# A change to a kernel

A Trainium2 kernel in raw Bass. Each change is traced through the code before it is run; then its result is given, and at the end why.

## The inputs

From the reference program:

~~~python
D_MODEL = 1024
BATCH = 1
SEQ = 1024
DEPTH = 1
N_MEM = 256
D_MIX = D_MODEL
POOL_WIDTH = D_MIX // 4
POOL_WINDOWS = (2, 4, 8, 16)
POOL_GROUP = POOL_WIDTH // 4
CONV_WIDTH = D_MIX // 4
CONV_KSIZE = 31
NSA_WIDTH = D_MIX - POOL_WIDTH - CONV_WIDTH
HEAD_DIM = 64
N_HEADS = NSA_WIDTH // HEAD_DIM
N_KV = 2
Q_PER_KV = N_HEADS // N_KV
KV_WIDTH = N_KV * HEAD_DIM
CMP_LEN = 32
CMP_STRIDE = 16
CMP_HIDDEN = 256
SEL_BLOCK = 64
N_SELECT = 16
WINDOW = 512
Q_BLOCK = 128
N_BRANCH = 3
N_BUCKETS = 32
MAX_EXACT = 16
MAX_DISTANCE = 128
XA_HEADS = 4
XA_HEAD_DIM = D_MODEL // XA_HEADS
D_FF = 4 * D_MODEL
EPS = 1e-6
NEG_INF = -1e30
FORCE = 1e30
IN_SPLITS = (POOL_WIDTH, 2 * CONV_WIDTH, NSA_WIDTH, 6 * KV_WIDTH, N_HEADS * N_BRANCH)
D_IN = POOL_WIDTH + 2 * CONV_WIDTH + NSA_WIDTH + 6 * KV_WIDTH + N_HEADS * N_BRANCH
kernel_name = 'hybrid_pool_conformer_nsa_decoder'
~~~

The reference program's inputs, by name, type and shape:

~~~text
x: float32 [1, 1024, 1024]
mem: float32 [1, 256, 1024]
rel_bias: float32 [32, 8]
mix_pre_g: float32 [1, 1024]
mix_post_g: float32 [1, 1024]
w_in: float32 [1, 1024, 2072]
pool_w: float32 [1, 4, 64, 64]
pool_scale: float32 [1, 256]
conv_w: float32 [1, 31, 256]
conv_b: float32 [1, 256]
conv_ln_g: float32 [1, 256]
conv_ln_b: float32 [1, 256]
conv_pw: float32 [1, 256, 256]
cmp_k_pos: float32 [1, 32, 64]
cmp_k_w1: float32 [1, 2048, 256]
cmp_k_w2: float32 [1, 256, 64]
cmp_v_pos: float32 [1, 32, 64]
cmp_v_w1: float32 [1, 2048, 256]
cmp_v_w2: float32 [1, 256, 64]
w_out: float32 [1, 1024, 1024]
xa_pre_g: float32 [1, 1024]
xa_post_g: float32 [1, 1024]
mem_g: float32 [1, 1024]
xa_wq: float32 [1, 1024, 1024]
xa_wk: float32 [1, 1024, 1024]
xa_wv: float32 [1, 1024, 1024]
xa_wo: float32 [1, 1024, 1024]
mlp_pre_g: float32 [1, 1024]
mlp_post_g: float32 [1, 1024]
mlp_w1: float32 [1, 1024, 4096]
mlp_w2: float32 [1, 4096, 1024]
~~~

## The kernel

This version passes the check below. Parts that the changes do not touch are left out, as marked.

~~~python
import math
import numpy as np
import concourse.bass as bass
from concourse import mybir
F32 = mybir.dt.float32
F32R = mybir.dt.float32r
BF16 = mybir.dt.bfloat16
ALU = mybir.AluOpType
ACT = mybir.ActivationFunctionType
AX = mybir.AxisListType
P = 128
SEQ, D = 1024, 1024
NT, KC = SEQ // P, D // P
MEM = 256
MT = MEM // P
HALF = 512
HD = 64
NH, NKV, QPK = 8, 2, 4
NCMP, CMP_STRIDE, CMP_LEN = 63, 16, 32
CPAD = 64
WIDE = 2 * P
KCW = CPAD * (NKV - 1) + WIDE
WIN_TILES = 512 // P
NEAR = 2 * P
TAPS = 31
CMP_HID = 256
XH = 4
FF = 4096
GROUP = 4
NGROUP = FF // P // GROUP
NBUCKET, MAX_EXACT, MAX_DIST = 32, 16, 128
NEG = -1e30
EPS = 1e-6
DMIN = -(CMP_STRIDE * (CPAD - 1) + CMP_LEN - 1)
ND = 992 - DMIN + 1
ZC = 120
OHR = 97
SM = {}
_at = 0
for _n, _w in (("conv_w", 2 * TAPS), ("conv_b", 2), ("ln_g", 2), ("ln_b", 2), ("pool_scale", 2),
               ("pos_k", 16), ("pos_v", 16), ("inv_win", 2), ("inv16", 32), ("valid", 1), ("eps", 1)):
    SM[_n] = (_at, _at + _w)
    _at += _w
SMW = _at
T_MEM = [("wk", m) for m in range(8)] + [("wv", m) for m in range(8)]
T_IN = [("in", m) for m in (2, 4, 3, 5, 0, 1, 13, 15, 16, 10, 11, 12, 14, 6, 7, 8, 9)]
TOK = (13, 15, 16)
T_Q = [("wq", m) for m in range(8)]
PIECES = T_MEM + T_IN + [("wout", k) for k in range(8)] + T_Q + [("wo", k) for k in range(8)]
N_IN = len(T_MEM)
N_OUT = N_IN + len(T_IN)
N_Q = N_OUT + 8
N_O = N_Q + 8
N_MLP = N_O + 8
J_Q = len(T_MEM) + len(T_IN)
J_MLP = J_Q + 8
POOL_STEPS = 24
CONV_PLAN = [0, 4, 9, 9, 9, 17, 25, 31, 37, 42, 45, 48, 52, 56, 60, 62]
def hybrid_layer(nc, a):
    def at(name, shape, dt, kb):
        return nc.alloc_sbuf_tensor_at(name, shape, dt, offset=BASE + int(kb * 1024))
    BASE = -(-nc.sbuf_base // 32) * 32
# ... lines 63 to 87 left out
    cm = [at("cm_k", [P, 16, NKV, NCMP], F32, 184), at("cm_v", [P, 16, NKV, NCMP], F32, 192)]
    ctmp = at("ctmp", [P, SEQ], F32, 176)
    cln = at("cln", [P, SEQ], F32, 180)
    tn = at("tn", [P, NH, NEAR], F32, 136)
    tc = at("tc", [P, NH, ZC], F32, 144)
# ... lines 93 to 111 left out
    acc = at("acc", [P, NT, D], F32, 64)
    hid_h = at("hid_h", [P, GROUP, SEQ], F32R, 96)
    hid_l = at("hid_l", [P, GROUP, SEQ], F32R, 112)
    w2_h = at("w2_h", [P, GROUP, D], F32R, 128)
    w2_l = at("w2_l", [P, GROUP, D], F32R, 144)
    rl = [at(f"rl{s}", [P, SEQ], F32, 160 + 4 * s) for s in range(2)]
    gain_f = at("gain_f", [P, D], F32, 168)
    junk_f = at("junk_f", [P, D], F32, 172)
    res_f = [at(f"res_f{s}", [P, D], F32, 176 + 4 * s) for s in range(2)]
    upd_f = [at(f"upd_f{s}", [P, D], F32, 160 + 4 * s) for s in range(2)]
    wraw = [at(f"wraw{s}", [P, D], F32, 176 + 4 * s) for s in range(2)]
    tw_h = [at(f"tw_h{s}", [P, KC, P], F32R, 184 + 8 * s) for s in range(2)]
    tw_l = [at(f"tw_l{s}", [P, KC, P], F32R, 188 + 8 * s) for s in range(2)]
    ident = at("ident", [P, P], F32, 200)
    ones = at("ones", [P, P], F32, 200.5)
    sm = at("sm", [P, SMW], F32, 201)
    gates = at("gates", [P, NT, 24], F32, 202)
    o_b = at("o_b", [HD, HALF], F32, 202.75)
    o_sum = at("o_sum", [P, 2, P], F32, 175)
    cw2k = at("cw2k", [P, 2, 2, HD], F32, 202.75)
    hid_c = at("hid_c", [P, 2, NKV * NCMP], F32, 203.75)
    kc_h = at("kc_h", [P, KCW], F32R, 192)
    kc_l = at("kc_l", [P, KCW], F32R, 193.25)
    vc = at("vc", [P, NKV, 2 * HD], F32R, 204.75)
    cw2v = at("cw2v", [P, 2, HD], F32, 206.25)
    half_neg = at("half_neg", [P, 16], F32, 206.75)
    ss = at("ss", [P, 10], F32, 206.875)
    rstd = at("rstd", [P, 10], F32, 206.9375)
    mx = at("mx", [P, 3], F32, 207)
    nmx = at("nmx", [P, 2, 2], F32, 207.0625)
    sums = at("sums", [P, 2, QPK, 3], F32, 205.75)
    rsum = at("rsum", [P, 2, QPK, 3], F32, 205.875)
    xs = at("xs", [P, 3, XH], F32, 207.3125)
    t16 = at("t16", [P, 16], F32, 207.375)
    ssb = at("ssb", [P, 2, 2], F32, 207.5)
    rsb = at("rsb", [P, 2, 2], F32, 207.5625)
    pw = at("pw", [P, 2, P], F32, 203.75)
    cpw = at("cpw", [P, 2, CMP_HID], F32, 44)
    oh = at("oh", [OHR, ND], BF16, 12)
    rb = at("rb", [3 * NBUCKET, NH], F32, 207.625)
    rb1 = at("rb1", [3 * NBUCKET, NH], F32, 207.65625)
    rb2 = at("rb2", [3 * NBUCKET, NH], F32, 207.6875)
    rhm = at("rhm", [3 * NBUCKET, 2, NH], BF16, 207.71875)
    relb = at("relb", [OHR, NH], BF16, 207.75)
    from contextlib import ExitStack
    ctx = ExitStack()
    with ctx:
        ps = ctx.enter_context(nc.psum_tensor("ps", [P, 8, HALF], F32))
        def sem(name):
            return ctx.enter_context(nc.semaphore(name))
        def pair(j):
            return ps[:, 2 * j:2 * j + 2, :].rearrange("p a b -> p (a b)")
        def smc(name, j=0, rows=slice(0, P)):
            return sm[rows, SM[name][0] + j:SM[name][0] + j + 1]
        raw_in = [sem("raw_in0"), sem("raw_in1")]
        wh_done, wl_done = sem("wh_done"), sem("wl_done")
        const_in, store0 = sem("const_in"), sem("store0")
        x_ld, mem_ld = [sem("x_ld0"), sem("x_ld1")], [sem("mem_ld0"), sem("mem_ld1")]
        ph_in, oh_in, wm_in, kv_in = sem("ph_in"), sem("oh_in"), sem("wm_in"), sem("kv_in")
        ss_n, rs_n, hn_n, tr_n, hh_n, hl_n, msq = (sem(n) for n in ("ss_n", "rs_n", "hn_n", "tr_n", "hh_n", "hl_n", "msq"))
        consts_set = sem("consts_set")
        gemm, ev_act, ev_dve, tok_tr, tok_ev = (sem(n) for n in ("gemm", "ev_act", "ev_dve", "tok_tr", "tok_ev"))
        sig_step, pool_step, conv_step = sem("sig_step"), sem("pool_step"), sem("conv_step")
        end = {n: sem("end_" + n) for n in ("pe", "act", "dve", "pool")}
        fb = {n: sem("fb_" + n) for n in (
            "rb", "relb", "tab", "tab_ev", "pool", "pool_h", "pool_l", "cm", "hid", "gelu", "kc", "kc_h", "kc_l",
            "vc", "vc_ev", "mean", "dev", "sq", "var", "var_ev", "sd", "z", "silu", "pw", "pw_h", "pw_l", "chain")}
        at_ = {n: sem("at_" + n) for n in (
            "qk", "chain", "max", "exp", "rs", "pn", "tr", "v_h", "v_l", "pt_h", "pt_l", "pv", "o_b", "o_sum", "o_h", "o_l")}
        bo = [{n: sem(f"bo{s}_" + n) for n in (
            "mm", "ss", "rs", "up", "x", "ss2", "rs2", "hn", "tr", "hh", "hl", "res0", "res1", "gain", "st0", "st1",
            "sq", "psq")}
            for s in range(2)]
        xa = {n: sem("xa_" + n) for n in ("q_ev", "s", "max", "exp", "pn", "tr", "pt", "pv", "oh", "ol", "chain")}
        ml = {n: sem("ml_" + n) for n in ("up", "relu", "sq", "hh", "hl", "dn", "acc", "ss", "rs", "y", "gain", "res0",
                                          "res1", "st0", "st1", "fin", "psq")}
        x_t = a["x"].rearrange("(t p) d -> t p d", p=P)
        x1_t = a["x1"].rearrange("(t p) d -> t p d", p=P)
        x2_t = a["x2"].rearrange("(t p) d -> t p d", p=P)
        out_t = a["out"].rearrange("(t p) d -> t p d", p=P)
        mem_t = a["mem"].rearrange("(t p) d -> t p d", p=P)
        def w_dram(name, c):
            if name in ("wout", "wo"):
                return a[name][c * P:(c + 1) * P, :]
            return a[name][c].rearrange("p k n -> p (k n)")
        def t_index(n):
            if n < N_OUT:
                return n
            return J_Q + n - N_Q if N_Q <= n < N_O else None
        def w_dest(n):
            j = t_index(n)
            if j is None:
                k = PIECES[n][1]
                return wb_h[:, k, :], wb_l[:, k, :]
            return (tw_h[j % 2][:, :, :].rearrange("p k n -> p (k n)"),
                    tw_l[j % 2][:, :, :].rearrange("p k n -> p (k n)"))
        READS = [PIECES[j][0] == "in" and PIECES[j][1] in (10, 11, 12, 14, 6, 7, 8, 9) for j in range(N_OUT)]
        def dve_reads(j):
            return sum(READS[:j + 1])
        TOK_AT = [j for j in range(N_OUT) if (8 <= j < N_IN) or (j >= N_IN and PIECES[j][1] in TOK)]
        SUB = [(i, g, kind) for i in range(NT) for g in range(NKV) for kind in (0, 1)]
        def tiles_of(s):
            i, _, kind = SUB[s]
            return i + 1 if kind == 0 else min(WIN_TILES + 1, i + 1) + 1
        def attention_order():
            n = len(SUB)
            out = [("row", 0, r) for r in range(QPK)]
            for s in range(n):
                tiles = tiles_of(s)
                before = [r * max(0, tiles - 2) // 3 for r in range(QPK)] if s + 1 < n else []
                for t in range(tiles + 1):
                    out += [("row", s + 1, r) for r, u in enumerate(before) if u == t]
                    if t < tiles:
                        out.append(("tile", s, t))
            return out
        ORDER = attention_order()
        TAKE, FINISH = {}, {}
        for _u in range(1, len(SUB) // 2):
            _tiles = [e for e in ORDER if e[0] == "tile" and e[1] >= 2 * _u]
            TAKE[_tiles[2]] = FINISH[_tiles[3]] = _u - 1
        TILE0 = [sum(tiles_of(s) for s in range(k)) for k in range(len(SUB) + 1)]
        def width(i, kind):
            return P * (i + 1) if kind == 0 else P * min(WIN_TILES + 1, i + 1)
        def row_at(i, kind):
            w = width(i, kind)
            return HALF - WIDE if w == 5 * P else (HALF if kind == 1 else 0)
        block = ctx.enter_context(nc.Block())
        @block.sync
        def _(sp):
            for n in range(N_MLP):
                if n == N_OUT:
                    sp.wait_ge(end["pe"], 3)
                if n >= 2:
                    sp.wait_ge(wl_done, n - 1)
                sp.dma_start(wraw[n % 2][:, :], w_dram(*PIECES[n])).then_inc(raw_in[n % 2], 16)
            def mlp_piece(g, c, w):
                n = N_MLP + c
                sp.wait_ge(wl_done, g * 8 + (n - 1))
                sp.dma_start(wraw[n % 2][:, :], w).then_inc(raw_in[n % 2], 16)
            with sp.Fori(0, NGROUP) as g:
                for c in range(GROUP):
                    mlp_piece(g, c, a["w1"][bass.ds(g * GROUP + c, 1)].rearrange("a p k n -> p (a k n)"))
                for c in range(GROUP):
                    mlp_piece(g, GROUP + c, a["w2"][bass.ds(g * GROUP + c, 1)].rearrange("a p n -> p (a n)"))
        @block.gpsimd
        def _(pool):
            pool.dma_start(gain_m[:, :], a["mem_g"].partition_broadcast(P)).then_inc(const_in, 16)
            pool.dma_start(gain_x[:, :], a["mix_pre_g"].partition_broadcast(P)).then_inc(const_in, 16)
            pool.dma_start(ident[:, :], a["ident"]).then_inc(const_in, 16)
            pool.dma_start(sm[:, :], a["small"]).then_inc(const_in, 16)
            pool.dma_start(pw[:, :, :], a["pool_w"]).then_inc(const_in, 16)
            for s in range(2):
                pool.dma_start(cw2k[:, :, s, :], a["cmp_k_w2"].rearrange("(t p) n -> p t n", p=P)).then_inc(const_in, 16)
            pool.dma_start(cw2v[:, :, :], a["cmp_v_w2"].rearrange("(t p) n -> p t n", p=P)).then_inc(const_in, 16)
            for s in range(3):
                pool.dma_start(rb[32 * s:32 * s + 32, :], a["rel_bias"]).then_inc(const_in, 16)
            pool.memset(half_neg[:, :], -0.5).then_inc(consts_set, 1)
            pool.memset(ones[:, :], 1.0 / 256).then_inc(consts_set, 1)
            pool.wait_ge(consts_set, 2)
            def inv_rms(src, dst, ready, chain, n, done):
                pool.wait_ge(ready[0], ready[1])
                pool.tensor_scalar(src, src, 1.0 / D, EPS, ALU.mult, ALU.add).then_inc(chain, 1)
                pool.wait_ge(chain, n)
                pool.tensor_tensor(dst, src, half_neg[:, 0:1], ALU.pow).then_inc(done, 1)
            for u in range(MT + NT):
                inv_rms(ss[:, u:u + 1], rstd[:, u:u + 1], (ss_n, u + 1), msq, u + 1, rs_n)
                if u + 2 < MT + NT:
                    pool.wait_ge(hn_n, u + 1)
                    pool.dma_start(x_in[u % 2][:, :], x_t[u + 2 - MT]).then_inc(x_ld[u % 2], 16)
            pool.wait_ge(ev_act, 8)
            pool.wait_ge(tok_ev, 8)
            pool.dma_start(a["kmd"], km0[:, :, :]).then_inc(store0, 16)
            pool.dma_start(a["vmd"], vm0[:, :, :]).then_inc(store0, 16)
            pool.wait_ge(store0, 32)
            pool.wait_ge(end["pe"], 1)
            pool.dma_start(oh[:, :], a["onehot"]).then_inc(oh_in, 16)
            pool.dma_start(cw1[0][:, :, :], a["cmp_k_w1"].rearrange("(j p) n -> p j n", p=P)).then_inc(ph_in, 16)
            pool.dma_start(cw1[1][:, :, :], a["cmp_v_w1"].rearrange("(j p) n -> p j n", p=P)).then_inc(ph_in, 16)
            pool.dma_start(cpw[:, :, :], a["conv_pw"].rearrange("(t p) n -> p t n", p=P)).then_inc(ph_in, 16)
            pool.wait_ge(fb["var_ev"], 1)
            pool.tensor_tensor(ctmp[:, :], cln[:, :], half_neg[:, 0:1].to_broadcast([P, SEQ]), ALU.pow).then_inc(fb["sd"], 1)
            pool.wait_ge(fb["hid"], 2)
            pool.dma_start(wm[:, :], a["winmask"]).then_inc(wm_in, 16)
            for what, s, r in ORDER:
                if what == "row":
                    i, g, kind = SUB[s]
                    h, w = QPK * g + r, width(i, kind)
                    c = rsum[:, kind, r, :]
                    pool.wait_ge(at_["rs"], s * QPK + r + 1)
                    if kind == 0:
                        pool.tensor_scalar(p_sel[:, r, 0:w], p_sel[:, r, 0:w], c[:, 1:2], gates[:, i, 3 * h + 1:3 * h + 2],
                                           ALU.mult, ALU.mult).then_inc(at_["pn"], 1)
                    else:
                        pool.tensor_scalar(p_win[:, r, 0:w], p_win[:, r, 0:w], c[:, 2:3], gates[:, i, 3 * h + 2:3 * h + 3],
                                           ALU.mult, ALU.mult)
                        cc = p_win[:, r, 5 * P:5 * P + CPAD]
                        pool.tensor_scalar(cc, cc, c[:, 0:1], gates[:, i, 3 * h:3 * h + 1], ALU.mult, ALU.mult)\
                            .then_inc(at_["pn"], 1)
            def block_out(s, src, dst, last_phase):
                b = bo[s]
                for n in ("pe", "act", "dve"):
                    pool.wait_ge(end[n], last_phase)
                pool.dma_start(gain_post[:, :], a[("mix_post_g", "xa_post_g")[s]].partition_broadcast(P)).then_inc(b["gain"], 16)
                pool.dma_start(gain_pre[:, :], a[("xa_pre_g", "mlp_pre_g")[s]].partition_broadcast(P)).then_inc(b["gain"], 16)
                for t in range(2):
                    pool.dma_start(res[t][:, :], src[t]).then_inc(b[f"res{t}"], 16)
                for t in range(NT):
                    inv_rms(ssb[:, 0, t % 2:t % 2 + 1], rsb[:, 0, t % 2:t % 2 + 1], (b["ss"], t + 1), b["sq"], 2 * t + 1, b["rs"])
                    inv_rms(ssb[:, 1, t % 2:t % 2 + 1], rsb[:, 1, t % 2:t % 2 + 1], (b["ss2"], t + 1), b["sq"], 2 * t + 2, b["rs2"])
                    pool.dma_start(dst[t], upd[t % 2][:, :]).then_inc(b[f"st{t % 2}"], 16)
                    if t + 2 < NT:
                        pool.dma_start(res[t % 2][:, :], src[t + 2]).then_inc(b[f"res{t % 2}"], 16)
                for t in range(2):
                    pool.wait_ge(b[f"st{t}"], 16 * (NT // 2))
            block_out(0, x_t, x1_t, 3)
            for n in ("pe", "act", "dve"):
                pool.wait_ge(end[n], 4)
            pool.dma_start(km[:, :, :], a["kmd"]).then_inc(kv_in, 16)
            pool.dma_start(vm[:, :, :], a["vmd"]).then_inc(kv_in, 16)
            block_out(1, x1_t, x2_t, 6)
            for n in ("pe", "act", "dve"):
                pool.wait_ge(end[n], 7)
            pool.dma_start(gain_f[:, :], a["mlp_post_g"].partition_broadcast(P)).then_inc(ml["gain"], 16)
            pool.wait_ge(wl_done, N_MLP + 8 * NGROUP)
            for t in range(2):
                pool.dma_start(res_f[t][:, :], x2_t[t]).then_inc(ml[f"res{t}"], 16)
            for t in range(NT):
                inv_rms(ssb[:, 0, t % 2:t % 2 + 1], rsb[:, 0, t % 2:t % 2 + 1], (ml["ss"], t + 1), ml["psq"], t + 1, ml["rs"])
                pool.wait_ge(ml["fin"], t + 1)
                pool.dma_start(out_t[t], upd_f[t % 2][:, :]).then_inc(ml[f"st{t % 2}"], 16)
                if t + 2 < NT:
                    pool.dma_start(res_f[t % 2][:, :], x2_t[t + 2]).then_inc(ml[f"res{t % 2}"], 16)
            for t in range(2):
                pool.wait_ge(ml[f"st{t}"], 16 * (NT // 2))
        def three_pass(pe, out, lh, ll, rh, rl_, first, last):
            nc.tensor.matmul(out, lh, rh, start=first, stop=False)
            nc.tensor.matmul(out, lh, rl_, start=False, stop=False)
            return nc.tensor.matmul(out, ll, rh, start=False, stop=last)
        def t_product(pe, j, rh, rl_, out, cols):
            for c0 in range(0, cols, HALF):
                w = min(HALF, cols - c0)
                for k in range(KC):
                    last = three_pass(pe, out[:, c0:c0 + w], tw_h[j % 2][:, k, :], tw_l[j % 2][:, k, :],
                                      rh[:, k, c0:c0 + w], rl_[:, k, c0:c0 + w], k == 0, k == KC - 1)
            return last
        def t_product_half(pe, j, out, hf):
            cs = slice(hf * HALF, (hf + 1) * HALF)
            return t_product(pe, j, hT_h[:, :, cs], hT_l[:, :, cs], out[:, cs], HALF)
        def n_product(pe, lh, ll, rh, rl_, out):
            for k in range(KC):
                last = three_pass(pe, out, lh[:, k], ll[:, k], rh[:, k], rl_[:, k], k == 0, k == KC - 1)
            return last
        @block.tensor
        def _(pe):
            pe.wait_ge(const_in, 16 * 11)
            def transposes(u, src, ready, need, done, free):
                pe.wait_ge(ready, need)
                if free is not None:
                    pe.wait_ge(*free)
                for k in range(KC):
                    last = nc.tensor.transpose(pair(2 + u % 2)[:, k * P:(k + 1) * P], src[:, k * P:(k + 1) * P], ident[:, :])
                last.then_inc(done, 1)
            def chunk(j):
                pe.wait_ge(wl_done, j + 1)
                if N_IN <= j < N_IN + 2:
                    pe.wait_ge(tok_ev, j - N_IN + 7)
                if j >= 2:
                    pe.wait_ge(ev_act, j - 1)
                    if dve_reads(j - 2):
                        pe.wait_ge(ev_dve, dve_reads(j - 2))
                if j < N_IN:
                    t_product(pe, j, mT_h, mT_l, pair(j % 2), MEM).then_inc(gemm, 1)
                else:
                    t_product(pe, j, hT_h, hT_l, pair(j % 2), SEQ).then_inc(gemm, 1)
# ... lines 386 to 420 left out
            def pool_product(c, out):
                for hf in range(2):
                    last = nc.tensor.matmul(out[:, hf * HALF:(hf + 1) * HALF], pw[:, c, :], pu[:, c, hf * HALF:(hf + 1) * HALF],
                                            start=True, stop=True)
                last.then_inc(fb["pool"], 1)
            def channel_mean(src, out, done):
                for hf in range(2):
                    for c in range(2):
                        last = nc.tensor.matmul(out[:, hf * HALF:(hf + 1) * HALF], ones[:, :], src[:, c, hf * HALF:(hf + 1) * HALF],
                                                start=c == 0, stop=c == 1)
                last.then_inc(done, 1)
# ... lines 432 to 445 left out
            pe.wait_ge(consts_set, 2)
            channel_mean(ca, pair(0), fb["mean"])
            pe.wait_ge(fb["pool_l"], 1)
            for z in range(ZC):
# ... lines 450 to 452 left out
            last.then_inc(fb["tab"], 1)
            pe.wait_ge(fb["sq"], 2)
            channel_mean(ch, pair(0), fb["var"])
            pe.wait_ge(ph_in, 48)
            pe.wait_ge(fb["tab_ev"], 1)
# ... lines 458 to 468 left out
            last.then_inc(fb["kc"], 1)
            pe.wait_ge(fb["silu"], 2)
            pe.wait_ge(fb["tab_ev"], 2)
            for m in range(2):
                for hf in range(2):
                    for c in range(2):
                        last = nc.tensor.matmul(ps[:, 2 - 2 * m + hf, :], cpw[:, c, m * P:(m + 1) * P],
                                                ca[:, c, hf * HALF:(hf + 1) * HALF], start=c == 0, stop=c == 1)
                last.then_inc(fb["pw"], 1)
                if m == 0:
                    pe.wait_ge(fb["gelu"], 2)
                    for g in range(NKV):
                        for ht in range(2):
                            last = nc.tensor.matmul(ps[0:NCMP, 5, 256 + HD * g:256 + HD * g + HD],
                                                    hid_c[:, ht, g * NCMP:(g + 1) * NCMP], cw2v[:, ht, :],
                                                    start=ht == 0, stop=ht == 1)
                    last.then_inc(fb["vc"], 1)
            pe.drain().then_inc(end["pe"], 1)
            for n in ("act", "dve"):
# ... lines 488 to 524 left out
            def key_tile_product(s, t):
# ... lines 526 to 534 left out
                if end_of_unit:
                    w, rows = vc[0:NCMP, g, :], slice(0, NCMP)
                else:
                    kt = t if kind == 0 else max(0, i - WIN_TILES) + t
# ... lines 539 to 558 left out
                def operands(t, hf, k):
                    ts, c = slice(t * P, (t + 1) * P), slice(hf * HALF, (hf + 1) * HALF)
                    return pair(t % 2)[:, c], hT_h[:, k, ts], hT_l[:, k, ts], wb_h[:, k, c], wb_l[:, k, c]
                def tile_t(t):
                    if t >= 2:
                        pe.wait_ge(b["up"], t - 1)
                    for hf in range(2):
                        for k in range(KC):
                            last = three_pass(pe, *operands(t, hf, k), k == 0, k == KC - 1)
                    last.then_inc(b["mm"], 1)
# ... lines 569 to 602 left out
            def x_scores(t):
                if t >= 2:
                    pe.wait_ge(xa["exp"], XH * (t - 1))
                for h in range(XH):
                    for c in range(2):
                        last = nc.tensor.matmul(pair(t % 2)[:, h * MEM:(h + 1) * MEM], xq[:, 2 * h + c, t * P:(t + 1) * P],
                                                km[:, 2 * h + c, :], start=c == 0, stop=c == 1)
                last.then_inc(xa["s"], 1)
            def x_transposes(t):
                pe.wait_ge(xa["pn"], t + 1)
                if t >= 1:
                    pe.wait_ge(xa["pt"], t)
                for m in range(MT):
                    for h in range(XH):
                        last = nc.tensor.transpose(pair(2)[:, (m * XH + h) * P:(m * XH + h + 1) * P],
                                                   xp[t % 2][:, h, m * P:(m + 1) * P], ident[:, :])
                last.then_inc(xa["tr"], 1)
            def x_values(t):
                pe.wait_ge(xa["pt"], t + 1)
                if t >= 1:
                    pe.wait_ge(xa["ol"], t)
                for c in range(KC):
                    for m in range(MT):
                        last = nc.tensor.matmul(pair(3)[:, c * P:(c + 1) * P], vm[:, m, c * P:(c + 1) * P],
                                                xpt[t % 2][:, m, c // 2, :], start=m == 0, stop=m == MT - 1)
                last.then_inc(xa["pv"], 1)
# ... lines 629 to 673 left out
        def _(act):
            def w_hi(n):
                act.wait_ge(raw_in[n % 2], 16 * (n // 2 + 1))
                j = t_index(n)
                if j is not None and j >= 2:
                    act.wait_ge(gemm, j - 1)
                nc.scalar.activation(w_dest(n)[0], wraw[n % 2][:, :], ACT.Copy).then_inc(wh_done, 1)
            def sum_squares(src, out, scratch, done):
                nc.scalar.activation(scratch, src, ACT.Square, accum_out=out).then_inc(done, 1)
# ... lines 683 to 687 left out
            def mem_copy(j):
                act.wait_ge(gemm, j + 1)
                if j < 8:
                    act.activation(km0[:, j, :], pair(j % 2)[:, 0:MEM], ACT.Copy).then_inc(ev_act, 1)
                else:
                    if j >= 10:
                        act.wait_ge(tok_tr, j - 9)
                    act.activation(vmt[j % 2][:, :], pair(j % 2)[:, 0:MEM], ACT.Copy).then_inc(ev_act, 1)
            def mem_values(j):
                act.wait_ge(tok_tr, j - 7)
                act.activation(vm0[:, :, (j - 8) * P:(j - 7) * P],
                               ps[:, 2 * (j % 2) + 1, 0:MEM].rearrange("p (t c) -> p t c", t=MT), ACT.Copy).then_inc(tok_ev, 1)
# ... lines 700 to 719 left out
            def take_tokens(k):
                act.wait_ge(tok_tr, 9 + k)
                if k < 2:
                    act.activation(v_sw[:, :, k, :], pair(2 + k).rearrange("p (t c) -> p t c", t=NT), ACT.Copy).then_inc(tok_ev, 1)
                else:
                    act.activation(gates[:, :, :], pair(2)[:, 0:24 * NT].rearrange("p (t c) -> p t c", t=NT),
                                   ACT.Sigmoid).then_inc(tok_ev, 1)
            for j in range(N_IN, N_OUT):
                act.wait_ge(gemm, j + 1)
                pp = pair(j % 2)
                m = PIECES[j][1]
                if m in TOK:
                    w = 24 if m == 16 else P
                    act.activation(tokT[TOK.index(m)][0:w, :], pp[0:w, :], ACT.Copy).then_inc(ev_act, 1)
                elif m in (0, 1):
                    act.activation(pu[:, m, :], pp, ACT.Copy).then_inc(ev_act, 1)
                elif m in (2, 3):
                    act.activation(ch[:, m - 2, :], pp, ACT.Copy).then_inc(ev_act, 1)
                elif m in (4, 5):
                    if m == 5:
                        act.wait_ge(sig_step, 1)
                    act.activation(sig[:, :], pp, ACT.Sigmoid).then_inc(ev_act, 1)
                elif m in (10, 11):
                    st = c_st[m - 10]
                    act.activation(st[0:HD, 0, :], pp[0:HD, :], ACT.Copy)
                    act.activation(st[0:HD, 1, :], pp[HD:P, :], ACT.Copy).then_inc(ev_act, 1)
                elif m in (12, 14):
                    kd = (m - 12) // 2
                    if m == 12:
                        act.wait_ge(store0, 32)
                    act.activation(k_h[0:HD, kd, 0, :], pp[0:HD, :], ACT.Copy)
                    act.activation(k_h[HD:P, kd, 0, :], pp[0:HD, :], ACT.Copy)
                    act.activation(k_h[0:HD, kd, 1, :], pp[HD:P, :], ACT.Copy)
                    act.activation(k_h[HD:P, kd, 1, :], pp[HD:P, :], ACT.Copy).then_inc(ev_act, 1)
                else:
                    if m == 6:
                        act.wait_ge(sig_step, 2)
                        act.wait_ge(pool_step, POOL_STEPS)
                    h = 2 * (m - 6)
                    act.activation(q_st[0:HD, h, :], pp[0:HD, :], ACT.Copy, scale=-HD ** -0.5)
                    act.activation(q_st[HD:P, h + 1, :], pp[HD:P, :], ACT.Copy, scale=-HD ** -0.5).then_inc(ev_act, 1)
                if j + 2 < N_OUT:
                    w_hi(j + 2)
                if j == N_IN:
                    mem_values(N_IN - 1)
                if j - 1 in TOK_AT and j > N_IN:
                    take_tokens(TOK_AT.index(j - 1) - 8)
            act.drain().then_inc(end["act"], 1)
            act.wait_ge(end["pe"], 1)
            def pooled_hi(c):
                act.wait_ge(fb["pool"], c + 1)
                act.activation(hT_h[:, c, :], pair(1 + 2 * c), ACT.Copy, scale=smc("pool_scale", c)).then_inc(fb["pool_h"], 1)
            def by_group(x):
                return x.rearrange("p (g c) -> p g c", g=NKV)
            pooled_hi(0)
            act.wait_ge(end["dve"], 1)
            act.wait_ge(fb["tab"], 1)
            act.wait_ge(fb["cm"], 2)
            act.activation(tn[:, :, :].rearrange("p h x -> p x h"), ps[:, 4:8, :].rearrange("p a (b h) -> p (a b) h", h=NH),
                           ACT.Copy).then_inc(fb["tab_ev"], 1)
            for c in range(2):
                act.wait_ge(fb["dev"], c + 1)
                act.activation(ch[:, c, :], ca[:, c, :], ACT.Square).then_inc(fb["sq"], 1)
            act.wait_ge(fb["tab"], 2)
            act.activation(tc[:, :, :].rearrange("p h x -> p x h"),
                           pair(1)[:, 0:NH * ZC].rearrange("p (z h) -> p z h", h=NH), ACT.Copy).then_inc(fb["tab_ev"], 1)
            act.wait_ge(fb["var"], 1)
            act.activation(cln[:, :], pair(0), ACT.Identity, bias=smc("eps")).then_inc(fb["var_ev"], 1)
            for c in range(2):
                act.wait_ge(fb["z"], c + 1)
                act.activation(ca[:, c, :], ca[:, c, :], ACT.Silu, bias=smc("ln_b", c), scale=smc("ln_g", c)).then_inc(fb["silu"], 1)
            for kv in range(2):
                act.wait_ge(fb["hid"], kv + 1)
                if kv == 1:
                    act.wait_ge(fb["kc"], 1)
                act.activation(hid_c[:, :, :], ps[:, 4 + kv, 0:252].rearrange("p (t c) -> p t c", t=2),
                               ACT.Gelu_apprx_tanh).then_inc(fb["gelu"], 1)
            act.wait_ge(fb["chain"], 2)
            act.activation(by_group(kc_h[:, 0:2 * CPAD])[:, :, 0:NCMP], by_group(ps[:, 4, 256:382]), ACT.Copy).then_inc(fb["kc_h"], 1)
            act.wait_ge(fb["hid"], 1)
            act.wait_ge(fb["z"], 2)
            act.activation(v_st[:, :, 0:HD], v_sw[:, :, :, :].rearrange("p t k (g d) -> p (t k g) d", g=NKV), ACT.Copy)\
                .then_inc(at_["v_h"], 1)
            pooled_hi(1)
            act.wait_ge(fb["vc"], 1)
            act.activation(vc[0:NCMP, :, 0:HD], by_group(ps[0:NCMP, 5, 256:256 + P]), ACT.Copy).then_inc(fb["vc_ev"], 1)
            for m in range(2):
                act.wait_ge(fb["pw"], m + 1)
                act.activation(hT_h[:, 2 + m, :], pair(1 - m), ACT.Copy).then_inc(fb["pw_h"], 1)
            act.drain().then_inc(end["act"], 1)
            for n in ("pe", "dve"):
                act.wait_ge(end[n], 2)
            def exp_row(s, r):
                i, g, kind = SUB[s]
                n = s * QPK + r
                act.wait_ge(at_["max"], n + 1)
                if s >= 2 and r == 0:
                    act.wait_ge(at_["tr"], TILE0[s - 1])
                w, b0 = width(i, kind), row_at(i, kind)
                nb = nmx[:, n % 2, :]
                sc = pair(n % 2)
                if kind == 0:
                    act.activation(p_sel[:, r, 0:w], sc[:, b0:b0 + w], ACT.Exp, bias=nb[:, 0:1], scale=-1.0,
                                   accum_out=sums[:, kind, r, 1:2]).then_inc(at_["exp"], 1)
                else:
                    act.activation(p_win[:, r, 0:w], sc[:, b0:b0 + w], ACT.Exp, bias=nb[:, 0:1], scale=-1.0,
                                   accum_out=sums[:, kind, r, 2:3])
                    act.activation(p_win[:, r, 5 * P:5 * P + CPAD], sc[:, 0:CPAD], ACT.Exp,
                                   bias=nb[:, 1:2], scale=-1.0, accum_out=sums[:, kind, r, 0:1]).then_inc(at_["exp"], 1)
            def copy_tile(s, t):
                n = TILE0[s] + t
                rows = NCMP if (SUB[s][2] == 1 and t == tiles_of(s) - 1) else P
                act.wait_ge(at_["tr"], n + 1)
                if n >= 3:
                    act.wait_ge(at_["pv"], n - 2)
                act.activation(pt_h[n % 3][0:rows, :], ps[0:rows, 4 + n % 2, :], ACT.Copy).then_inc(at_["pt_h"], 1)
            def take_output(unit):
                act.wait_ge(at_["pv"], TILE0[2 * unit + 2])
                if unit >= 1:
                    act.wait_ge(at_["o_sum"], unit)
                act.activation(o_b[:, :], ps[HD:P, 6 + unit % 2, :], ACT.Copy).then_inc(at_["o_b"], 1)
            def output_hi(unit):
                i, g = unit // NKV, unit % NKV
                act.wait_ge(at_["o_sum"], unit + 1)
                act.activation(hT_h[:, 4 + 2 * g:6 + 2 * g, i * P:(i + 1) * P], o_sum[:, :, :], ACT.Copy).then_inc(at_["o_h"], 1)
            act.wait_ge(at_["v_l"], 1)
            waiting = None
            for what, s, k in ORDER:
                if what == "tile":
                    copy_tile(s, k)
                if waiting:
                    exp_row(*waiting)
                waiting = (s, k) if what == "row" and k < QPK - 1 else None
                if what == "row" and not waiting:
# ... lines 854 to 902 left out
            for t in range(NT + 2):
                if t < NT:
# ... lines 905 to 907 left out
                    for h in range(XH):
                        act.activation(xp[t % 2][:, h, :], pair(t % 2)[:, h * MEM:(h + 1) * MEM], ACT.Exp,
                                       bias=xs[:, 0, h:h + 1], accum_out=xs[:, 1, h:h + 1]).then_inc(xa["exp"], 1)
                if 1 <= t <= NT:
                    act.wait_ge(xa["tr"], t)
# ... lines 913 to 924 left out
            def w_hi_mlp(g, c):
                n = N_MLP + c
                k, c = divmod(c, 2 * GROUP)
                act.wait_ge(raw_in[n % 2], g * (16 * 4) + 16 * (n // 2 + 1))
                if c < GROUP:
                    j = J_MLP + c
                    act.wait_ge(ml["up"], g * GROUP + (k * GROUP + c + 1))
                    dst = tw_h[j % 2][:, :, :].rearrange("p k n -> p (k n)")
                else:
                    act.wait_ge(ml["dn"], g * (2 * NT) + 1)
                    dst = w2_h[:, c - GROUP, :]
                act.activation(dst, wraw[n % 2][:, :], ACT.Copy).then_inc(wh_done, 1)
# ... lines 937 to 945 left out
            def hidden(g, c):
                act.wait_ge(ml["up"], g * GROUP + (c + 3))
                act.wait_ge(ml["hl"], g * GROUP + (c + 1))
                act.activation(rl[c % 2][:, :], pair(c % 2), ACT.Relu).then_inc(ml["relu"], 1)
                act.wait_ge(ml["relu"], g * GROUP + (c + 3))
                act.activation(rl[c % 2][:, :], rl[c % 2][:, :], ACT.Square).then_inc(ml["sq"], 1)
                act.wait_ge(ml["sq"], g * GROUP + (c + 1))
                act.wait_ge(ml["dn"], g * (2 * NT) + 1)
                act.activation(hid_h[:, c, :], rl[c % 2][:, :], ACT.Copy).then_inc(ml["hh"], 1)
# ... lines 955 to 979 left out
        def _(dve):
            V = nc.vector
            def w_lo(n):
                dve.wait_ge(wh_done, n + 1)
                dst, hi = w_dest(n)[1], w_dest(n)[0]
                V.tensor_tensor(dst, wraw[n % 2][:, :], hi.bitcast(F32), ALU.subtract).then_inc(wl_done, 1)
# ... lines 986 to 1007 left out
            def pooled(ins):
                pstep[0] += 1
                ins.then_inc(pool_step, 1)
                dve.wait_ge(pool_step, pstep[0])
            def window_sum(dst, src, d, rows):
                pooled(V.tensor_tensor(dst[rows, d:], src[rows, d:], src[rows, 0:SEQ - d], ALU.add))
                pooled(V.tensor_copy(dst[rows, 0:d], src[rows, 0:d]))
            def mean_minus(c, src, rows):
                u = pu[:, c, :]
                pooled(V.tensor_tensor(t16[rows, :], src[rows, 0:16], sm[rows, SM["inv16"][0] + 16 * c:SM["inv16"][0] + 16 * c + 16], ALU.mult))
                pooled(V.tensor_tensor(u[rows, 0:16], t16[rows, :], u[rows, 0:16], ALU.subtract))
                pooled(V.scalar_tensor_tensor(u[rows, 16:], src[rows, 16:], smc("inv_win", c, rows), u[rows, 16:], ALU.mult, ALU.subtract))
            lo_rows, hi_rows, all_rows = slice(0, HD), slice(HD, P), slice(0, P)
            def pool_tile(c):
# ... lines 1022 to 1034 left out
            def conv_taps(n0, n1):
                for n in range(n0, min(n1, 2 * TAPS)):
                    c, d = n // TAPS, n % TAPS
                    w = smc("conv_w", c * TAPS + TAPS - 1 - d)
                    if d == 0:
                        ins = V.tensor_scalar(ca[:, c, :], ch[:, c, :], w, smc("conv_b", c), ALU.mult, ALU.add)
                    else:
                        ins = V.scalar_tensor_tensor(ca[:, c, d:], ch[:, c, 0:SEQ - d], w, ca[:, c, d:], ALU.mult, ALU.add)
                    ins.then_inc(conv_step, 1)
                    dve.wait_ge(conv_step, n + 1)
            def glu(c):
                V.tensor_tensor(ch[:, c, :], ch[:, c, :], sig[:, :], ALU.mult).then_inc(sig_step, 1)
                dve.wait_ge(sig_step, c + 1)
            fbc = [0]
            def chained(ins, s=fb["rb"]):
                fbc[0] += 1
                ins.then_inc(s, 1)
                dve.wait_ge(s, fbc[0])
            R = slice(0, 3 * NBUCKET)
            chained(V.memset(relb[96:97, :], -NEG))
            chained(V.tensor_scalar(rb[R, :], rb[R, :], -1.0, None, ALU.mult))
            chained(V.tensor_copy(rhm[R, 0, :], rb[R, :]))
            chained(V.tensor_tensor(rb1[R, :], rb[R, :], rhm[R, 0, :], ALU.subtract))
            chained(V.tensor_copy(rhm[R, 1, :], rb1[R, :]))
            chained(V.tensor_tensor(rb2[R, :], rb1[R, :], rhm[R, 1, :], ALU.subtract))
            chained(V.tensor_copy(relb[0:32, :], rhm[0:32, 0, :]))
            chained(V.tensor_copy(relb[32:64, :], rhm[32:64, 1, :]))
            V.tensor_copy(relb[64:96, :], rb2[64:96, :]).then_inc(fb["relb"], 1)
            for j in range(N_IN, N_OUT):
                m = PIECES[j][1]
                pp = pair(j % 2)
                if m in (0, 1, 4, 5) or READS[j]:
                    dve.wait_ge(ev_act, j + 1)
                if m in (4, 5):
                    glu(m - 4)
                elif m in (10, 11):
                    st = c_st[m - 10]
                    V.tensor_copy(st[HD:P, 0, 0:SEQ - 1], pp[0:HD, 1:SEQ])
                    V.tensor_copy(st[HD:P, 1, 0:SEQ - 1], pp[HD:P, 1:SEQ]).then_inc(ev_dve, 1)
                elif m in (12, 14):
                    kd = (m - 12) // 2
                    for g in range(NKV):
                        rows = slice(HD * g, HD * g + HD)
                        for e in range(2):
                            last = V.tensor_tensor(k_l[HD * e:HD * e + HD, kd, g, :], pp[rows, :],
                                                   k_h[rows, kd, g, :].bitcast(F32), ALU.subtract)
                    last.then_inc(ev_dve, 1)
                elif m in (6, 7, 8, 9):
                    h = 2 * (m - 6)
                    V.scalar_tensor_tensor(q_st[HD:P, h, :], pp[0:HD, :], -HD ** -0.5, q_st[0:HD, h, :].bitcast(F32),
                                           ALU.mult, ALU.subtract)
                    V.scalar_tensor_tensor(q_st[0:HD, h + 1, :], pp[HD:P, :], -HD ** -0.5, q_st[HD:P, h + 1, :].bitcast(F32),
                                           ALU.mult, ALU.subtract).then_inc(ev_dve, 1)
                if j + 2 < N_OUT:
                    w_lo(j + 2)
                if m in (0, 1):
                    pool_tile(m)
                elif j >= N_IN + 2:
                    n = j - N_IN - 2
                    conv_taps(CONV_PLAN[n], CONV_PLAN[n + 1])
            dve.wait_ge(tok_ev, 11)
            V.tensor_scalar(gates[:, 0, 0:24:3], gates[:, 0, 0:24:3], smc("valid"), None, ALU.mult)
            dve.drain().then_inc(end["dve"], 1)
            for n in ("pe", "act"):
                dve.wait_ge(end[n], 1)
            def pooled_lo(c):
                dve.wait_ge(fb["pool_h"], c + 1)
                V.scalar_tensor_tensor(hT_l[:, c, :], pair(1 + 2 * c), smc("pool_scale", c), hT_h[:, c, :].bitcast(F32),
                                       ALU.mult, ALU.subtract).then_inc(fb["pool_l"], 1)
            def by_group(x):
                return x.rearrange("p (g c) -> p g c", g=NKV)
            pooled_lo(0)
            for kv in range(2):
                for j in range(16):
                    last = V.tensor_scalar(cm[kv][:, j, :, :], c_st[kv][:, :, 2 * j:2 * j + CMP_STRIDE * (NCMP - 1) + 1:CMP_STRIDE],
                                           smc(("pos_k", "pos_v")[kv], j), None, ALU.add)
                last.then_inc(fb["cm"], 1)
            dve.wait_ge(fb["mean"], 1)
            for c in range(2):
                V.tensor_tensor(ca[:, c, :], ca[:, c, :], pair(0), ALU.subtract).then_inc(fb["dev"], 1)
            dve.wait_ge(fb["sd"], 1)
            for c in range(2):
                V.tensor_tensor(ca[:, c, :], ca[:, c, :], ctmp[:, :], ALU.mult).then_inc(fb["z"], 1)
            dve.wait_ge(fb["hid"], 2)
            V.memset(kc_h[:, :].bitcast(F32), 0.0).then_inc(fb["chain"], 1)
            V.memset(kc_l[:, :].bitcast(F32), 0.0).then_inc(fb["chain"], 1)
            dve.wait_ge(fb["chain"], 2)
            dve.wait_ge(fb["kc_h"], 1)
            V.tensor_tensor(by_group(kc_l[:, 0:2 * CPAD])[:, :, 0:NCMP], by_group(ps[:, 4, 256:382]),
                            by_group(kc_h[:, 0:2 * CPAD])[:, :, 0:NCMP].bitcast(F32), ALU.subtract).then_inc(fb["kc_l"], 1)
            dve.wait_ge(at_["v_h"], 1)
            V.tensor_tensor(v_st[:, :, HD:P], v_sw[:, :, :, :].rearrange("p t k (g d) -> p (t k g) d", g=NKV),
                            v_st[:, :, 0:HD].bitcast(F32), ALU.subtract).then_inc(at_["v_l"], 1)
            pooled_lo(1)
            dve.wait_ge(fb["vc_ev"], 1)
            V.tensor_tensor(vc[0:NCMP, :, HD:P], by_group(ps[0:NCMP, 5, 256:256 + P]), vc[0:NCMP, :, 0:HD].bitcast(F32),
                            ALU.subtract)
            for m in range(2):
                dve.wait_ge(fb["pw_h"], m + 1)
                V.tensor_tensor(hT_l[:, 2 + m, :], pair(1 - m), hT_h[:, 2 + m, :].bitcast(F32), ALU.subtract).then_inc(fb["pw_l"], 1)
            dve.drain().then_inc(end["dve"], 1)
            for n in ("pe", "act"):
                dve.wait_ge(end[n], 2)
            step = [0]
            def link(ins):
                step[0] += 1
                ins.then_inc(at_["chain"], 1)
                dve.wait_ge(at_["chain"], step[0])
            def row_max(s, r):
                i, g, kind = SUB[s]
                n = s * QPK + r
                h = QPK * g + r
                w, b0 = width(i, kind), row_at(i, kind)
                sc = pair(n % 2)[:, b0:b0 + w]
                near = min(w, NEAR)
                far = w - near
                dve.wait_ge(at_["qk"], n + 1)
                if n >= 2:
                    dve.wait_ge(at_["exp"], n - 1)
                part, top = mx[:, n % 2:n % 2 + 1], nmx[:, n % 2, :]
                init = 3.0e38
                if kind == 1 and w == 5 * P:
                    link(V.tensor_tensor_reduce(sc[:, 0:far], sc[:, 0:far], wm[:, :], 1.0, init, ALU.add, ALU.min, part))
                    init = part
                elif far:
                    link(V.tensor_reduce(part, sc[:, 0:far], AX.X, ALU.min))
                    init = part
                last = V.tensor_tensor_reduce(sc[:, far:w], sc[:, far:w], tn[:, h, NEAR - near:NEAR], 1.0, init, ALU.add,
                                              ALU.min, top[:, 0:1])
                if kind == 1:
                    cc = pair(n % 2)[:, 0:CPAD]
                    z0 = 56 - 8 * i
                    last = V.tensor_tensor_reduce(cc, cc, tc[:, h, z0:z0 + CPAD], 1.0, 3.0e38, ALU.add, ALU.min, top[:, 1:2])
                last.then_inc(at_["max"], 1)
            def row_sum(s, r):
                dve.wait_ge(at_["exp"], s * QPK + r + 1)
                cs = slice(1, 2) if SUB[s][2] == 0 else slice(0, 3, 2)
                if s * QPK + r >= 2 * QPK:
                    dve.wait_ge(at_["pn"], s * QPK + r - 2 * QPK + 2)
                V.reciprocal(rsum[:, SUB[s][2], r, cs], sums[:, SUB[s][2], r, cs]).then_inc(at_["rs"], 1)
            def copy_lo(s, t):
                n = TILE0[s] + t
                rows = NCMP if (SUB[s][2] == 1 and t == tiles_of(s) - 1) else P
                dve.wait_ge(at_["pt_h"], n + 1)
                V.tensor_tensor(pt_l[n % 3][0:rows, :], ps[0:rows, 4 + n % 2, :], pt_h[n % 3][0:rows, :].bitcast(F32),
                                ALU.subtract).then_inc(at_["pt_l"], 1)
            def output_sum(unit):
                dve.wait_ge(at_["o_b"], unit + 1)
                if unit >= 1:
                    dve.wait_ge(at_["o_l"], unit)
                for e in range(2):
                    parts = (x.rearrange("p (c e q) -> p c e q", e=2, q=P)[:, :, e, :] for x in (o_b[:, :], ps[0:HD, 6 + unit % 2, :]))
                    last = V.tensor_tensor(o_sum[HD * e:HD * e + HD, :, :], *parts, ALU.add)
                last.then_inc(at_["o_sum"], 1)
            def output_lo(unit):
                i, g = unit // NKV, unit % NKV
                dve.wait_ge(at_["o_h"], unit + 1)
                dst = (slice(0, P), slice(4 + 2 * g, 6 + 2 * g), slice(i * P, (i + 1) * P))
                V.tensor_tensor(hT_l[dst], o_sum[:, :, :], hT_h[dst].bitcast(F32), ALU.subtract).then_inc(at_["o_l"], 1)
# ... lines 1194 to 1253 left out
            def x_link(ins):
                xstep[0] += 1
                ins.then_inc(xa["chain"], 1)
                dve.wait_ge(xa["chain"], xstep[0])
            for t in range(NT + 2):
                if t < NT:
# ... lines 1260 to 1262 left out
                    dve.wait_ge(xa["exp"], XH * (t + 1))
                    x_link(V.reciprocal(xs[:, 2, :], xs[:, 1, :]))
                    for h in range(XH):
                        last = V.tensor_scalar(xp[t % 2][:, h, :], xp[t % 2][:, h, :], xs[:, 2, h:h + 1], None, ALU.mult)
# ... lines 1267 to 1277 left out
            def w_lo_mlp(g, c):
                n = N_MLP + c
                dve.wait_ge(wh_done, g * 8 + (n + 1))
                c %= 2 * GROUP
                if c < GROUP:
                    j = J_MLP + c
                    hi, lo = (w[j % 2][:, :, :].rearrange("p k n -> p (k n)") for w in (tw_h, tw_l))
                else:
                    hi, lo = w2_h[:, c - GROUP, :], w2_l[:, c - GROUP, :]
                V.tensor_tensor(lo, wraw[n % 2][:, :], hi.bitcast(F32), ALU.subtract).then_inc(wl_done, 1)
# ... lines 1288 to 1293 left out
            def hidden_lo(g, c):
                dve.wait_ge(ml["hh"], g * GROUP + (c + 1))
                V.tensor_tensor(hid_l[:, c, :], rl[c % 2][:, :], hid_h[:, c, :].bitcast(F32), ALU.subtract).then_inc(ml["hl"], 1)
            def split_group(g):
                hidden_lo(g, 0)
                w_lo_mlp(g, 2)
                hidden_lo(g, 1)
                w_lo_mlp(g, 3)
                w_lo_mlp(g, 4)
                hidden_lo(g, 2)
                w_lo_mlp(g, 5)
                w_lo_mlp(g, 6)
                hidden_lo(g, 3)
                w_lo_mlp(g, 7)
            def add(g, idx, first=False):
                t, hf = idx // 2, idx % 2
                o = acc[:, t, hf * HALF:(hf + 1) * HALF]
                dve.wait_ge(ml["dn"], g * (2 * NT) + (idx + 2))
                if first:
                    V.tensor_copy(o, ps[:, 4 + idx % 4, :]).then_inc(ml["acc"], 1)
                else:
                    V.tensor_tensor(o, o, ps[:, 4 + idx % 4, :], ALU.add).then_inc(ml["acc"], 1)
            def mlp_group(g, first=False):
                split_group(g)
                for idx in range(2 * NT):
                    add(g, idx, first)
                    if idx in (3, 5):
                        w_lo_mlp(g, 8 + (idx - 3) // 2)
            def output_tile(t):
                u = upd_f[t % 2][:, :]
                dve.wait_ge(ml["rs"], t + 1)
                if t >= 2:
                    dve.wait_ge(ml[f"st{t % 2}"], 16 * (t // 2))
                V.scalar_tensor_tensor(u, acc[:, t, :], rsb[:, 0, t % 2:t % 2 + 1], gain_f[:, :], ALU.mult,
                                       ALU.mult).then_inc(ml["y"], 1)
                dve.wait_ge(ml["y"], t + 1)
                dve.wait_ge(ml[f"res{t % 2}"], 16 * (t // 2 + 1))
                V.tensor_tensor(u, u, res_f[t % 2][:, :], ALU.add).then_inc(ml["fin"], 1)
# ... lines 1332 to 1343 left out
def kernel(**inputs):
# ... lines 1345 to 1348 left out
    def chunks(w):
        return c(w.reshape(KC, P, -1, P).transpose(2, 1, 0, 3))
    def cols(w):
        return w.reshape(2, P).T
    w_in = v["w_in"][0]
    small = np.zeros((P, SMW), np.float32)
    def put(name, x):
        small[:, SM[name][0]:SM[name][1]] = x
# ... lines 1357 to 1366 left out
    put("valid", (np.arange(P)[:, None] >= CMP_LEN - 1).astype(np.float32))
    put("eps", EPS)
    pool_w = np.zeros((P, 2, P), np.float32)
    for g in range(4):
# ... lines 1371 to 1394 left out
    aps = {k: nc.dram_tensor("in_" + k, w.shape, mybir.dt.from_np(w.dtype), kind="ExternalInput").ap() for k, w in arrays.items()}
    for k, shape in (("x1", (SEQ, D)), ("x2", (SEQ, D)), ("kmd", (P, KC, MEM)), ("vmd", (P, MT, D))):
        aps[k] = nc.dram_tensor(k, shape, F32, kind="Internal").ap()
    aps["out"] = nc.dram_tensor("out", (SEQ, D), F32, kind="ExternalOutput").ap()
# ... lines 1399 to 1402 left out
~~~

## The check

Each version is built for the chip and then run in the instruction-level simulator with its race detector on. The run must end, and the outputs must be finite and agree with the reference within bounds. A version can fail by a data race, a semaphore race, a deadlock, NaN or inf, wrong values, a read of memory that it has not written, or a refusal by the build. The simulator fills memory that was never written with NaN and refuses most reads of bytes that still belong to an earlier tile.

## Change 1, to the kernel above

~~~diff
--- before.py
+++ after.py
@@ -175,7 +175,7 @@
         end = {n: sem("end_" + n) for n in ("pe", "act", "dve", "pool")}
         fb = {n: sem("fb_" + n) for n in (
             "rb", "relb", "tab", "tab_ev", "pool", "pool_h", "pool_l", "cm", "hid", "gelu", "kc", "kc_h", "kc_l",
-            "vc", "vc_ev", "mean", "dev", "sq", "var", "var_ev", "sd", "z", "silu", "pw", "pw_h", "pw_l", "chain")}
+            "vc", "vc_ev", "mean", "dev", "sq", "var", "sd", "rec", "z", "silu", "pw", "pw_h", "pw_l", "chain")}
         at_ = {n: sem("at_" + n) for n in (
             "qk", "chain", "max", "exp", "rs", "pn", "tr", "v_h", "v_l", "pt_h", "pt_l", "pv", "o_b", "o_sum", "o_h", "o_l")}
         bo = [{n: sem(f"bo{s}_" + n) for n in (
@@ -288,8 +288,6 @@
             pool.dma_start(cw1[0][:, :, :], a["cmp_k_w1"].rearrange("(j p) n -> p j n", p=P)).then_inc(ph_in, 16)
             pool.dma_start(cw1[1][:, :, :], a["cmp_v_w1"].rearrange("(j p) n -> p j n", p=P)).then_inc(ph_in, 16)
             pool.dma_start(cpw[:, :, :], a["conv_pw"].rearrange("(t p) n -> p t n", p=P)).then_inc(ph_in, 16)
-            pool.wait_ge(fb["var_ev"], 1)
-            pool.tensor_tensor(ctmp[:, :], cln[:, :], half_neg[:, 0:1].to_broadcast([P, SEQ]), ALU.pow).then_inc(fb["sd"], 1)
             pool.wait_ge(fb["hid"], 2)
             pool.dma_start(wm[:, :], a["winmask"]).then_inc(wm_in, 16)
             for what, s, r in ORDER:
@@ -784,7 +782,7 @@
             act.activation(tc[:, :, :].rearrange("p h x -> p x h"),
                            pair(1)[:, 0:NH * ZC].rearrange("p (z h) -> p z h", h=NH), ACT.Copy).then_inc(fb["tab_ev"], 1)
             act.wait_ge(fb["var"], 1)
-            act.activation(cln[:, :], pair(0), ACT.Identity, bias=smc("eps")).then_inc(fb["var_ev"], 1)
+            act.activation(cln[:, :], pair(0), ACT.Sqrt, bias=smc("eps")).then_inc(fb["sd"], 1)
             for c in range(2):
                 act.wait_ge(fb["z"], c + 1)
                 act.activation(ca[:, c, :], ca[:, c, :], ACT.Silu, bias=smc("ln_b", c), scale=smc("ln_g", c)).then_inc(fb["silu"], 1)
@@ -1112,7 +1110,8 @@
             dve.wait_ge(fb["mean"], 1)
             for c in range(2):
                 V.tensor_tensor(ca[:, c, :], ca[:, c, :], pair(0), ALU.subtract).then_inc(fb["dev"], 1)
-            dve.wait_ge(fb["sd"], 1)
+            V.reciprocal(ctmp[:, :], cln[:, :]).then_inc(fb["rec"], 1)
+            dve.wait_ge(fb["rec"], 1)
             for c in range(2):
                 V.tensor_tensor(ca[:, c, :], ca[:, c, :], ctmp[:, :], ALU.mult).then_inc(fb["z"], 1)
             dve.wait_ge(fb["hid"], 2)
~~~

### Trace

1. The diff, hunk by hunk.
 - Semaphore names: `"var_ev"` leaves `fb`, `"rec"` enters; `"sd"` stays.
 - Pool: `pool.wait_ge(fb["var_ev"], 1)` and the `ALU.pow` op from `cln` to `ctmp` (with `fb["sd"]`) are removed.
 - Scalar: `cln` is now `ACT.Sqrt` of `pair(0)` plus eps, incrementing `fb["sd"]`.
 - Vector: `dve.wait_ge(fb["sd"], 1)` is removed; `V.reciprocal(ctmp, cln)` increments `fb["rec"]`, then `dve.wait_ge(fb["rec"], 1)`.

2. Names. Does any printed line still use `fb["var_ev"]`? The Pool wait and the Scalar increment both go in the diff, and no other printed line names it. The semaphore count is unchanged: one out, one in. `fb["rec"]` is incremented once and waited once, both on Vector, so that wait is met whenever the reciprocal completes.

3. Scalar operand legality. `ACT.Sqrt` reads PSUM `pair(0)`, 1024 fp32 over two banks, with bias `smc("eps")`, a [P,1] SBUF operand, as before. Output `cln` is [P, 1024] in SBUF. The function is one the Trainium skill's ScalarE page lists. Values: sqrt(var + 1e-6) followed by a reciprocal gives the same quantity as pow(-0.5), provided the reciprocal reads the finished `cln`.

4. Who orders the reciprocal's read of `cln` after the Scalar write? Vector order in this phase: `pooled_lo(0)`, the `cm` loops, `dve.wait_ge(fb["mean"], 1)`, two subtracts incrementing `fb["dev"]`, then at once `V.reciprocal(ctmp[:, :], cln[:, :])`. Between `dev` and the reciprocal no wait stands. The last semaphore seen is `fb["mean"]` at 1.

5. Where is the Scalar write in time? Scalar waits `fb["dev"]` at c+1 and squares into `ch`, incrementing `fb["sq"]`. Tensor waits `fb["sq"]` at 2, then `channel_mean(ch, pair(0), fb["var"])`. Scalar waits `fb["tab"]` at 2, copies `tc`, waits `fb["var"]` at 1, then writes `cln` and increments `fb["sd"]`. So the write depends on both `dev` increments, two Square activations, four 512-column matmuls, and the Sqrt. The reciprocal depends on none of these.

6. Does some later wait close it? `fb["sd"]` has one incrementer now and no waiter in the printed lines. `dve.wait_ge(fb["rec"], 1)` waits only for the reciprocal's own completion, after the read. The next is `dve.wait_ge(fb["hid"], 2)`, later still. Vector's in-order queue says nothing about Scalar; the Trainium skill's architecture overview states that engines run in parallel and synchronise only through semaphores. The access pair, Scalar write of `cln` and Vector read of `cln`, is therefore unordered.

7. Which bytes would the read see? `cln` sits at 180 KiB for 4 KiB. In the printed allocations this range is also `wraw[1]` (176 + 4·1 = 180). In the first phase it received weight pieces, including those for n below N_OUT; the sync engine writes piece n = N_OUT only after `end["pe"]` at 3. So the reciprocal reads leftover raw weights, already written bytes, not unwritten ones. A zero or a negative weight would give inf or a wrong scale, but that is downstream. Whether the simulator treats the bytes as another tile's is doubtful, since raw `alloc_sbuf_tensor_at` aliases here by design in the passing code's `wraw`/`res_f` overlaps, which are ordered by semaphores.

8. `ctmp` at 176 KiB: its readers are the two multiplies, after `fb["rec"]` at 1, so write-to-read on Vector is closed. Its previous holder is `wraw[0]`: the last readers are Scalar's `w_hi` and Vector's `w_lo` of the first phase, done before `end["act"]`, which Vector waits, and before Vector's own drain. Closed.

9. Removed Pool lines. The Pool wait on `var_ev` also held back `pool.wait_ge(fb["hid"], 2)` and the `winmask` load. `fb["hid"]` at 2 comes from the left-out part of the Tensor code, after `fb["tab_ev"]`; the `wm` address is left out. No cycle arises: Vector reaches `z` sooner, and Scalar's `fb["z"]` wait is still met.

10. A second effect: the multiplies into `ca` now may run while Scalar's `Square` still reads `ca`. Formerly the `sd` wait, through `var` and `sq`, ordered them. Only the reciprocal's duration now stands between, and it is no semaphore. That is a second unordered pair, write after read on `ca`.

11. Weighing. Two unordered pairs follow from the missing `fb["sd"]` wait. The `cln` pair is certain: the read can start right after `dev`, while the write needs a chain starting at `dev`. The race detector is expected to report `cln` first; wrong or infinite values would be a later consequence. Forecast: a data race.

Verdict before the run: it fails with a data race (chance of passing: 2 in 100).

### Result

The version read memory that it had not written, or went out of bounds.

~~~text
RuntimeError: Attempt to read data for sbuf tensor cln_84 (id: 41) accessed memory that's potentially conflicting with
  - wraw1_129 (line 61, 
~~~

## Trying a fix

Steps 4 to 6 found this fault: the reciprocal's read of `cln` has no wait behind the Scalar write. The message names that read, tensor `cln_84` (id 41), against `wraw1_129`, the alias of step 7; the list of conflicting tensors is cut after `(line 61, `. A repair must supply a Vector wait on `fb["sd"]` before the read.

~~~diff
--- before.py
+++ after.py
@@ -1111,4 +1111,5 @@
             for c in range(2):
                 V.tensor_tensor(ca[:, c, :], ca[:, c, :], pair(0), ALU.subtract).then_inc(fb["dev"], 1)
+            dve.wait_ge(fb["sd"], 1)
             V.reciprocal(ctmp[:, :], cln[:, :]).then_inc(fb["rec"], 1)
             dve.wait_ge(fb["rec"], 1)
~~~

`fb["sd"]` rises once, when `ACT.Sqrt` has written `cln`, so the read follows the write. The same wait puts the multiplies into `ca` behind both Squares, through `fb["sq"]` and `fb["var"]`. No cycle arises, as the Scalar write needs only `dev` and earlier counts from Vector. The remaining risks are the accuracy of the square root and reciprocal, and left-out users of `ctmp` near 176 KiB; both look small. Chance of passing: 91 in 100.

The patched version passed the check.

The patched version passed; it was not run on a chip. The run confirms the wait on `fb["sd"]` and the values of square root and reciprocal within the check's bounds. No run tested the pair on `ca` alone. The patch cures the fault and gives up nothing of the change: the square root stays on Scalar and the reciprocal on Vector. It gives back only the wait that the change had deleted.

## Why change 1 failed

The rule that decides the case is the check's own: most reads of bytes that still belong to an earlier tile are refused. Before the change, Vector waited for `fb["sd"]` and Pool's `pow` waited for `var_ev`, so each read followed the write it needed.

A chip would be harmed: the skill's architecture page orders engines only by semaphores, so the reciprocal would take leftover bytes. By the printed allocations and the message these are the raw weights of `wraw[1]`; some allocations are left out, so another tensor may have written there since. No chip run shows it.

The trace in hindsight. Steps 4 to 6 found the missing wait. Step 7 computed the overlap with `wraw[1]` rightly, and its "already written bytes, not unwritten ones" holds for the memory itself: the bytes were written, but under another name. It went wrong in doubting the refusal because aliasing is "by design in the passing code". It did not ask who owns the range at the moment of the read. Ordered aliasing passes because the new name writes first; here `cln` had no write before its read.

Step 11 therefore ranked the race detector's report above a refusal that needs only the read to come first. Step 5's remark that the write depends on both `dev` increments, beside step 4's finding of no wait after them, pointed to a read that comes first.

The second pair of step 10, Square reading `ca` against the multiplies writing it, is also real by the code but was not reported. The patched version does not have it: `fb["sd"]` follows `fb["var"]`, which follows `fb["sq"]` at 2.

To carry over. When a change moves the consumer of a buffer to another engine, check that a wait before the read itself orders it behind the write, on the producer's semaphore or on a later one that can rise only after it. If the buffer shares its address with an earlier tensor and the read comes before its first write, expect this simulator to refuse the read instead of reporting a race.
